# A change to a kernel

A Trainium2 kernel in raw Bass. Each change is traced through the code before it is run; then its result is given, and at the end why.

## The inputs

From the reference program:

~~~python
D_MODEL = 1024
BATCH = 1
SEQ = 512
DEPTH = 2
GRID_W = 64
CTX_LEN = 256
N_MIXERS = 2
HEAD_DIM = 64
NORM_EPS = 1e-6
ATTN_SCALE = HEAD_DIM ** -0.5
A_HEADS = 16
A_KV_HEADS = 4
A_GROUP = A_HEADS // A_KV_HEADS
A_WIDTH = A_HEADS * HEAD_DIM
A_KV_WIDTH = A_KV_HEADS * HEAD_DIM
A_IN = 2 * A_WIDTH + 2 * A_KV_WIDTH
ROPE_THETA = 10000.0
ROPE_AXIS_DIM = HEAD_DIM // 2
ROPE_HALF = ROPE_AXIS_DIM // 2
Q_BLOCK = 128
B_HEADS = 16
B_WIDTH = B_HEADS * HEAD_DIM
B_IN = 4 * B_WIDTH
WIN_R = 8
WIN_C = 16
N_A_LAYERS = (DEPTH + N_MIXERS - 1) // N_MIXERS
N_B_LAYERS = DEPTH // N_MIXERS
DEPTH_2 = 1
M_HEADS = 4
M_HEAD_DIM = 256
M_WIDTH = M_HEADS * M_HEAD_DIM
M_CHUNK = 64
CONV_WIDTH = 4
N_HEADS = 8
N_KV_GROUPS = 2
N_HPG = N_HEADS // N_KV_GROUPS
N_HEAD_DIM = 64
N_WIDTH = N_HEADS * N_HEAD_DIM
N_KV_WIDTH = N_KV_GROUPS * N_HEAD_DIM
CMP_BLOCK = 32
CMP_STRIDE = 16
CMP_HIDDEN = 128
SEL_BLOCK = 64
SEL_TOPK = 16
WINDOW = 512
ROPE_THETA_2 = 500000.0
ROPE_DIM = N_HEAD_DIM // 4
def setup_inputs(seed=0):
    out = dict(first_inputs(seed))
    for name, value in second_inputs(seed + 1).items():
        if name != "x":
            out[name + "_2"] = value
    return out
def setup_inputs(seed=0):
    import zlib
    import numpy as np
    out = dict(_drawn_inputs(seed))
    spreads = {}
    factors = {'ctx': 2.834,
     'norm_g': 8.0,
     'b_mod': 8.0,
     'a_q_norm_g': 8.0,
     'a_k_norm_g': 8.0,
     'b_rpb': 8.0,
     'final_norm_g': 2.75,
     'norm_g_2': 3.229,
     'conv_q_b_2': 64.0,
     'conv_k_b_2': 64.0,
     'b_igate_2': 200.0,
     'mh_norm_g_2': 6.322,
     'cmp_pos_k_2': 8.0,
     'cmp_w1_k_2': 3.198,
     'cmp_w2_k_2': 3.309,
     'cmp_pos_v_2': 7.344,
     'b_nsa_gate_2': 8.0}
    for name, (base, spread) in spreads.items():
        noise = np.random.default_rng([zlib.crc32(name.encode()), seed]).standard_normal(out[name].shape)
        drawn = base * np.exp(spread * noise) if base else spread * noise
        out[name] = __import__('jax').numpy.asarray(drawn.astype(out[name].dtype))
    for name, factor in factors.items():
        out[name] = (out[name] * factor).astype(out[name].dtype)
    return out
~~~

## The kernel

This version passes the check below. Parts that the changes do not touch are left out, as marked.

~~~python
from contextlib import ExitStack
from dataclasses import dataclass
import numpy as np
import concourse.bass as bass
from concourse import mybir
ALU = mybir.AluOpType
ACT = mybir.ActivationFunctionType
AX = mybir.AxisListType
F32 = mybir.dt.float32
I32 = mybir.dt.int32
F32R = mybir.dt.float32r
P = 128
T = 512
LC = 256
NT = T + LC
# ... lines 16 to 21 left out
FULL, XONLY = ((0, T), (T, NT)), ((0, T),)
# ... lines 23 to 69 left out
    def by(self, *key):
        c = self.count
        c.n += c.step
        assert self.value.setdefault(key, c.n) == c.n, key
        return c.sem, c.step
    def __call__(self, *key):
        return self.count.sem, self.value[key] if self.count.counted else 1
class Unwritten:
    def then_inc(self, sem, step):
        return self
    def nothing(self, *a, **k):
        return self
    wait_ge = matmul = transpose = activation = copy = mul = nothing
    tensor_tensor = tensor_scalar = scalar_tensor_tensor = tensor_copy = nothing
    tensor_reduce = reciprocal = memset = affine_select = tensor_tensor_scan = dma_start = nothing
class Waits:
    def __init__(self, eng):
        self.eng, self.passed = eng, {}
    def wait_ge(self, sem, value):
        if value > self.passed.get(id(sem), 0):
            self.passed[id(sem)] = value
            self.eng.wait_ge(sem, value)
# ... lines 92 to 105 left out
    def take(self, user, *release):
        g = self.groups[self.n % len(self.groups)]
        self.n += 1
        self.order.hold(user, g, *(release if isinstance(release[0], list) else [list(release)]))
        return g[0]
def build(nc, wu, vp, cc, cs1, xt, biasb, pos, out):
    ctx = ExitStack()
    with ctx:
# ... lines 114 to 129 left out
        CS = sb("CS", [P, 2 * T])
# ... lines 131 to 159 left out
        def bank(b, n=512):
            return PS[:, 512 * b:512 * b + n]
# ... lines 162 to 168 left out
        s_proj = signal("projected")
        s_zero, s_silu, s_cs32, s_half = signal("cs32_zero"), signal("silu"), signal("cs32"), signal("half")
        s_modmm, s_mrow, s_modtr, s_mod = signal("mod_sums"), signal("mod_row"), signal("mod_turned"), signal("mod")
# ... lines 172 to 179 left out
        s_qsq, s_qraw, s_qsum, s_qvar, s_qrs = (signal("query_" + n) for n in ("squares", "raw", "sums", "var", "rs"))
        s_qrot, s_qsin, s_qcos, s_qrope = (signal("query_" + n) for n in ("rotated", "sin", "cos", "roped"))
        s_tanh, s_gate = signal("gate_tanh"), signal("gate")
# ... lines 183 to 190 left out
        s_pad, s_cp, s_conv, s_cth, s_cv = (signal("conv_" + n) for n in ("pad", "copied", "summed", "tanh", "done"))
# ... lines 192 to 202 left out
        s_pcs, s_pc, s_pce, s_pct, s_pcT = (signal("cmp_" + n) for n in ("scores", "work", "exp", "turn", "turned"))
        s_nth, s_nz = signal("n_gate_tanh"), signal("n_gate")
        s_ga, s_wa, s_mg, s_gbt, s_wb, s_mgb, s_sum, s_fin = (signal("x_" + n) for n in ("ga", "wa", "merged_a", "gb", "wb", "merged_b", "merged", "final"))
        plan, before, last = [], {}, {}
        def do(*item):
            plan.append(item)
        class Order:
            @staticmethod
            def hold(user, group, *release):
                before[user] = [r for b in group for r in last.get(b, ())]
                for i, b in enumerate(group):
                    last[b] = list(release[i if len(release) > 1 else 0])
        def ring(*groups):
            return Ring(Order, *groups)
        def run(g):
            for _ in g:
                pass
# ... lines 220 to 244 left out
        def flush():
            quick[0] = True
            while pieces:
                tick()
            quick[0] = False
        class Unit:
            def __init__(self, *key):
                n = self.n = used[0]
                assert UNITS[n] == key, (UNITS[n], key)
                used[0] += 1
                self.plain = key[0] in PLAIN
                if not self.plain and n not in started:
                    split(n)
                while any(m <= n for m, _ in pieces):
                    tick()
            def done(self, ev, *key):
                unit_end[self.n] = (ev, key)
                if self.plain:
                    load(self.n + 2)
                split_ready()
        def unit_w(n, kk=8):
            return W[:, n % 2, :].rearrange("p (k f) -> p k f", k=kk)
        def pj(key, un, lo, hi, f0, phase, o, ks=range(8)):
            groups[key] = Group(key, un.n, False, lo, hi, f0, 128, phase, o)
            for k in ks:
                if k % 4 == 3:
                    tick()
                do("proj", key, k)
                yield (hi - lo) / 100
        def pjt(key, un, tile, phase, o):
# ... lines 275 to 277 left out
            for k in range(8):
                do("proj", key, k)
                yield 256 / 100
        modw, modps, modlast = {}, {}, [None, None]
        early = [AR[:, a:a + 2048] for a in (8448, 10496, 13056, 15104)]
# ... lines 283 to 289 stand in the diff
            modlast[b] = (l, u)
            do("mod_mm", l, u)
# ... lines 292 to 299 stand in the diff
            for u in us:
                un = Unit("mod", l, u)
                yield from mod_unit(l, u, pr, unit_w(un.n), (s_w[un.n % 2], (un.n,)), lambda: un.done(s_modmm, l, u))
        def early_unit(n, pr):
            w = early[n % 4].rearrange("p (k f) -> p k f", k=8)
            return mod_unit(0, EARLY[n], pr, w, (s_early[n % 4], (n,)), lambda: None)
# ... lines 306 to 322 left out
        def norm_sums(name, p, pr):
            norms[name].sums[p] = bank(pr.take(("nsum", name, p), (s_var, (name, p))))
            do("norm_sums", name, p)
        def close(name, p, pr):
            norm_sums(name, p, pr)
# ... lines 328 to 354 left out
        WIDE = ring((0, 1), (2, 3), (4, 5), (6, 7))
        ONE = ring(*[(i,) for i in range(8)])
        MODS = ring((2,), (3,))
# ... lines 358 to 361 left out
        mod = [smc(48).rearrange("p (f j) -> p f j", j=2) for _ in range(2)]
        FIRST = ring(*[(i,) for i in range(2, 8)])
# ... lines 364 to 378 left out
        def keys_rows(j, ks):
            lo, hi = FULL[j]
            for m in range(2):
                run(pj(("ak", m, j), un, lo, hi, 128 * m, "a", K4[m][:, lo:hi], ks))
# ... lines 383 to 385 left out
        next(first[0])
# ... lines 387 to 391 left out
        next(first[1])
        norm_sums("a", 1, FIRST)
        run(first[0])
        run(first[1])
# ... lines 396 to 434 left out
        C1, S1 = CS[:, 0:T], CS[:, T:2 * T]
        ksq, krr = [tmpS, PbA[0]], [PTbA[0], PTbA[1]]
        qtmp = [PbA[1] if pair == 0 else tmpS for pair in range(8)]
# ... lines 438 to 440 left out
        vr = ring((0,), (1,), (2,))
        def values(ss):
            for s in ss:
                o = bank(vr.take(("av", s), (s_av, (s,))))
                run(pjt(("av", s), unv, s, "a", o))
# ... lines 446 to 448 left out
        key_work = [lambda: do("a_key_sums"), lambda: [do("a_key_norm", m) for m in range(2)], lambda: [do("a_key_rope", m) for m in range(2)]]
        @dataclass
        class Step:
# ... lines 452 to 468 left out
            turn: object = None
# ... lines 470 to 472 left out
        BLOCK, PAUSE = -1, -2
        done_a, posted, ready_q, ready_z, aun = set(), set(), set(), set(), {}
        def until(cond):
            while not cond():
                yield BLOCK
        def chain(*gens):
            for g in gens:
                yield from g
        def attention(name, todo, S, TP, Pb, PTb, O, fill, work, after_pv, after_score=None):
            N = len(todo)
            debt = [0.0]
            def scores(n):
                s = steps[name, n] = todo[n][1]()
                s.pb, s.pt = [Pb[2 * (n % 2) + h] for h in range(2)], PTb
                s.turn = [[], []]
# ... lines 488 to 491 left out
                do("score_max", name, n, 0)
# ... lines 493 to 497 left out
                do("score_max", name, n, 1)
                do("score_exp", name, n, 1)
                do("score_norm", name, n, 0)
                if after_score:
                    after_score(n)
            def trans(n, h):
                s = steps[name, n]
                nt = s.n // 128
                for q0 in range(0, nt, 4):
                    on_act = (q0 == 0 and nt > 4) or (nt <= 4 and h == 1)
                    ev = s_turned_act if on_act else s_turned_dve
                    b = TP.take(("turn", name, n, h, q0), (ev, (name, n, h, q0)))
                    s.turn[h].append((q0, min(4, nt - q0), bank(b), on_act))
                do("turn", name, n, h)
            def outp(n):
                s = steps[name, n]
                if s.first or not s.final:
                    O.take(("pv", name, n), (s_post, (name, n if s.final else n + 1)))
                do("pv", name, n)
                after_pv(n)
            rate = work / (2 * sum(t[2] for t in todo))
            def fill_in(n):
                debt[0] = min(debt[0], 60) + (rate * todo[n][2] if n < N else 0)
                while debt[0] > 0:
                    x = next(fill, None)
# ... lines 523 to 525 left out
            for n in range(N + 2):
                if n < N:
                    while not todo[n][0]():
                        x = next(fill)
# ... lines 530 to 536 left out
                if n <= N:
                    fill_in(n)
                    if n:
                        trans(n - 1, 1)
                    if n < N:
                        do("score_norm", name, n, 1)
                    fill_in(n)
            run(fill)
        SA, TA = ring((0, 1, 2, 3)), ring((4,), (5,))
        OA, FA = ring((5,)), ring((6,), (7,))
# ... lines 547 to 578 stand in the diff
            for tile in range(6):
                def make(tile=tile):
                    l = [qT[pair % 2][64 * h:64 * h + 64, tile * 128:tile * 128 + 128] for h in range(2)]
                    spans, vs_ = (((0, T, 0), (T, NT, T)), range(6)) if tile < 4 else (((0, LC, T),), (4, 5))
# ... lines 583 to 587 left out
                out_.append((lambda tile=tile: pair in ready_q and (pair == 7 or tile == 0 or pair in ready_z), make,
                             1.0 if tile < 4 else 0.7))
            return out_
        def posted_a(n):
            s = steps["a", n]
            posted.add(s.pair)
            if s.tile == 5:
                done_a.add(s.pair)
        def parts_a(k):
            for j, (lo, hi) in enumerate(FULL):
                after = [(s_gated, ("a", j)) if k == 7 else (s_post, ("a", 6 * k + 5)), (s_proj, ("az", 7, 1))]
                parts("o", k, j, zT.at(k, lo, hi), after, "pool" if k % 2 == 0 else "dve")
        def begin_out(name, phase, part, done, pr):
            un = Unit(name, 0)
            led = {(m, 0): bank(pr.take((name, m, 0), (s_res, (name, m, 0)))) for m in (0, 1)}
            for k in range(10):
                if k < 7:
                    yield from until(lambda: k in done)
                    part(k)
                    yield 3 if k != 2 else PAUSE
                if k >= 3:
                    for m in (0, 1):
# ... lines 610 to 640 stand in the diff
        do("a_last_gate")
        residual = {}
        def out_proj(name, l, spans, perm, phase, stats, mods=()):
            mod_ = iter(())
            residual[name] = (l, perm)
            for u in range(4):
                if u == 0:
                    un, led = begun[name] if name in begun else (Unit(name, 0), {})
                    for j, (lo, hi) in enumerate(spans):
                        for m in (0, 1):
                            if (m, j) not in led:
                                led[m, j] = bank(LEAD.take((name, m, j), (s_res, (name, m, j))))
                                run(pj((name, m, j), un, lo, hi, 128 * m, phase, led[m, j], range(7)))
                else:
                    un = Unit(name, u)
                for m in (2 * u, 2 * u + 1):
                    for j, (lo, hi) in enumerate(spans):
                        if u == 0:
                            run(pj((name, m, j), un, lo, hi, 128 * m, phase, led[m, j], range(7, 8)))
                        else:
                            o = bank(ONE.take((name, m, j), (s_res, (name, m, j))))
                            run(pj((name, m, j), un, lo, hi, 128 * (m % 2), phase, o))
                        run(mod_)
# ... lines 664 to 667 left out
                un.done(s_proj, name, 2 * u + 1, len(spans) - 1)
                if u < len(mods):
                    mod_ = mod_units(mods[u][0], mods[u][1:], ONE)
                    next(mod_)
            run(mod_)
        LEAD = ring((2,), (3,))
        parts_a(7)
        norm("b", Arena(6144), X_CTX, [(s_post, ("a", 47))], lambda k, p: [(s_res, ("aout", k, p))])
        out_proj("aout", 0, FULL, False, "o", ["b"], MA[12:])
# ... lines 677 to 684 left out
        LED = ring(*[(b,) for b in range(2, 8) if b // 2 != b0 // 2][-3:])
# ... lines 686 to 705 left out
        def gen_b(a, pr):
            for m in (2 * a, 2 * a + 1):
                yield from until(lambda: m < 4 or m - 4 in pairs_b)
                un = Unit("bqk", m)
                todo = [(("bq", m), 0, T, 0, (s_bq, (m,))), (("bk", m, 0), 0, T, 128, (s_bk, (m, 0))), (("bk", m, 1), T, NT, 128, (s_bk, (m, 1)))]
                led = [bank(LED.take(g, rel)) for g, lo, hi, f0, rel in todo] if m == 0 else []
                if led:
                    for k in range(8):
                        for o, (g, lo, hi, f0, rel) in zip(led, todo):
                            run(pj(g, un, lo, hi, f0, "b", o, (k,)))
                for z, (g, lo, hi, f0, rel) in enumerate(todo):
                    if not led:
                        yield from pj(g, un, lo, hi, f0, "b", bank(pr.take(g, rel)))
                    do("b_query" if z == 0 else "b_key", *g[1:])
                    yield 3
                un.done(s_proj, "bk", m, 1)
            yield from until(lambda: a < 2 or 2 * a - 3 in pairs_b)
            un = Unit("bv", a)
            for s in range(6):
                o = bank(pr.take(("bv", a, s), (s_bv, (a, s))))
                yield from pjt(("bv", a, s), un, s, "b", o)
                do("b_value", a, s)
                yield 2
            un.done(s_proj, "bv", a, 5)
            do("b_value_cross", a)
            ready_b.add(a)
            yield 1
        def gen_z(a, pr):
            yield from until(lambda: not a or 2 * a - 1 in gated_b)
            un = Unit("bz", a)
            for m in (2 * a, 2 * a + 1):
                o = bank(pr.take(("bz", m), (s_gate, ("b", m))))
                yield from pj(("bz", m), un, 0, T, 128 * (m % 2), "b", o)
# ... lines 739 to 741 left out
                yield 3
            un.done(s_proj, "bz", 2 * a + 1)
# ... lines 744 to 830 left out
        un = Unit("gw")
# ... lines 832 to 922 left out
        rot, rotlast = {}, [None]
# ... lines 924 to 938 left out
        un = Unit("nc")
# ... lines 940 to 946 left out
        un = Unit("nk")
# ... lines 948 to 964 left out
        un = Unit("nv")
# ... lines 966 to 984 left out
        for u in range(2):
# ... lines 986 to 990 left out
                cps["turn", tile] = bank(TPC.take(("cmpt", tile), (s_pcT, (tile,))))
# ... lines 992 to 994 left out
            un.done(s_proj, "nz", tile)
# ... lines 996 to 1001 left out
        SC = ring((0, 1))
        TC = ring((2,), (3,))
        OC, FC = ring((4,)), ring((5,), (6,), (7,))
        wps = {}
        def gen_c():
            for j in range(4):
                un = Unit("ga", j)
                for m in range(2):
                    g = ("ga", j, m)
                    o = bank(FC.take(g, (s_ga, (j, m))))
                    yield from pj(g, un, 0, T, 128 * m, "h", o)
                    do("x_ga", j, m)
                un.done(s_proj, "ga", j, 1)
                un = Unit("wa", j)
                for m in range(2):
                    tick()
                    wps["wa", j, m] = (un.n, bank(FC.take(("wa", j, m), (s_mg, (j, m)))))
                    for k in range(8):
                        do("x_wa", j, m, k)
                        yield 9
                    do("x_merge_a", j, m)
                un.done(s_wa, j, 1)
        def steps_c(pair):
            out_ = []
            g = pair // 2
            for tile in range(4):
                for q_, (kk, vv) in enumerate(((ksd, vs_), (kwd, vw_))):
# ... lines 1029 to 1039 left out
        for j in range(4):
            un = Unit("gb", j)
            for m in range(2):
                g = ("gb", j, m)
                o = bank(ONE.take(g, (s_gbt, (2 * j + m,))))
                run(pj(g, un, 0, T, 128 * m, "h", o))
                do("x_gb", j, m)
            un.done(s_proj, "gb", j, 1)
        for jj in range(2):
            un = Unit("wb", jj)
# ... lines 1050 to 1056 left out
            un.done(s_wb, f)
# ... lines 1058 to 1064 left out
        def free(w, user):
            for ev, key in before[user]:
                w.wait_ge(*ev(*key))
# ... lines 1068 to 1078 left out
        def tensor(e, w):
            def proj(g, k):
                G = groups[g]
                if k == 0:
                    free(w, g)
# ... lines 1084 to 1096 left out
                    e.matmul(o, wh, xl, start=False, stop=False)
                    t = e.matmul(o, wl, xh, start=False, stop=(k == 7))
                if k == 7:
# ... lines 1100 to 1115 stand in the diff
                    t = e.matmul(o[:, 2 * q:2 * q + 2], mrow[b][:, 128 * q:128 * q + 128], c("pick"), start=True, stop=True)
                t.then_inc(*s_modtr.by(l, u))
            def norm_sums(name, p):
                N = norms[name]
                free(w, ("nsum", name, p))
# ... lines 1121 to 1126 left out
            def rbroad(name, i):
                if i == 0:
                    free(w, {"a": "RA", "b": "RB", "c": "R1", "d": "R2", "e": "RE"}[name])
# ... lines 1130 to 1138 left out
            def a_key_norm(m):
# ... lines 1140 to 1146 left out
            def a_key_rope(m):
                w.wait_ge(*s_kn(m))
                e.matmul(K4[m][:, 0:T], c("p1"), krr[m][:, 0:T], start=True, stop=True).then_inc(*s_krot.by(m))
            def a_query_sums(pair):
                free(w, ("aqs", pair))
                w.wait_ge(*s_qsq(pair, 1))
# ... lines 1153 to 1159 stand in the diff
            def score(name, n):
                s = steps[name, n]
                free(w, ("score", name, n))
# ... lines 1163 to 1169 left out
            def turn(name, n, h):
                s = steps[name, n]
                for (q0, m, o, on_act) in s.turn[h]:
                    free(w, ("turn", name, n, h, q0))
# ... lines 1174 to 1177 left out
            def pv(name, n):
                s = steps[name, n]
                if ("pv", name, n) in before:
                    free(w, ("pv", name, n))
# ... lines 1182 to 1193 left out
                for h in range(2):
                    for (q0, m, o, on_act) in s.turn[h]:
# ... lines 1196 to 1201 left out
            def m_gates():
                free(w, "gw")
# ... lines 1204 to 1212 left out
            def m_gate_col(x):
                free(w, ("gcol", x))
# ... lines 1215 to 1231 left out
            def m_exp(hd):
                free(w, ("mE", hd))
                w.wait_ge(*s_nM())
                e.matmul(mps["E", hd], selv[0:4, hd, :], nM, start=True, stop=True).then_inc(*s_eb.by(hd))
            def m_qk(hd, j):
                free(w, ("mqk", hd, j))
# ... lines 1238 to 1242 left out
            def m_num(hd, m):
                free(w, ("mnum", hd, m))
# ... lines 1245 to 1249 left out
            def m_den(hd):
                free(w, ("mden", hd))
# ... lines 1252 to 1256 left out
            def m_var(hd):
                free(w, ("mvar", hd))
# ... lines 1259 to 1264 left out
            def m_scale(hd):
                free(w, ("mhb", hd))
# ... lines 1267 to 1271 left out
            def n_rotate(key):
                src, (ev, k), dst, o, prev = rot[key]
                free(w, ("nrot", key))
                w.wait_ge(*ev(*k))
                e.matmul(o, c("p2"), src, start=True, stop=True).then_inc(*s_nrot.by(key))
            def n_hidden(m):
                n, o = w1[m]
                free(w, ("w1", m))
# ... lines 1280 to 1284 left out
            def n_cmp_out():
                free(w, ("w2", 0))
                w.wait_ge(*s_hid(0))
                e.matmul(w2o[0][:, 0:62], v("w2k"), hid[0][:, 0:62], start=True, stop=True).then_inc(*s_w2.by(0))
                free(w, ("w2", 1))
# ... lines 1290 to 1293 left out
            def cmp(tile):
                free(w, ("cmp", tile))
# ... lines 1296 to 1303 left out
            def cmp_turn(tile):
                free(w, ("cmpt", tile))
                w.wait_ge(*s_pc(tile, "p"))
                for g in range(2):
                    t = e.transpose(cps["turn", tile][:, 128 * g:128 * g + 128], pc[tile % 2][:, 128 * g:128 * g + 128], c("id"))
                t.then_inc(*s_pct.by(tile))
            def x_wa(j, m, k):
                n, o = wps["wa", j, m]
                if k == 0:
                    free(w, ("wa", j, m))
# ... lines 1314 to 1318 left out
            def x_wb(f):
                n, j, m, o = wps["wb", f]
                free(w, ("wb", f))
                w.wait_ge(*s_w[n % 2](n))
                w.wait_ge(*s_post("c", 31))
                for k in range(4):
# ... lines 1325 to 1331 stand in the diff
        def scalar(e, w):
            def silu():
                w.wait_ge(*s_v())
                e.activation(cs, v("c"), ACT.Silu).then_inc(*s_silu.by())
            def split(n, q):
# ... lines 1337 to 1341 left out
                e.copy(WH[:, PART[n], a:z], W[:, n % 2, a:z]).then_inc(*s_wh.by(n, q))
            def mod_row(l, u):
                wt, by, b, prev = modw[l, u]
# ... lines 1345 to 1351 stand in the diff
                await_all(w, N.source(k, p))
                await_all(w, N.first)
                if k > 2:
# ... lines 1355 to 1358 left out
            def scale_ctx(l):
# ... lines 1360 to 1362 left out
                e.copy(Rc, Rb[:, T:NT]).then_inc(*s_rc.by(l))
            def scale(l, k):
# ... lines 1365 to 1367 left out
                e.activation(H.at(k, 0, T), hb.at(k, 0, T), ACT.Identity, bias=mod[l][:, k, 0:1]).then_inc(*s_xh.by(phase, k, 0))
            def scale_ctx_k(l, k):
                a, Rb, rb, perm, hb, phase, first = scaled[l]
                w.wait_ge(*s_scaled_ctx(l, k))
                e.copy(H.at(k, T, NT), hb.at(k, T, NT)).then_inc(*s_xh.by(phase, k, 1))
            def parts(phase, k, j):
                src, after = partsrc[phase, k, j]
                lo, hi = FULL[j]
                await_all(w, after)
                e.copy(H.at(k, lo, hi), src).then_inc(*s_xh.by(phase, k, j))
# ... lines 1378 to 1381 left out
            def a_key_rope(m):
                w.wait_ge(*s_krope(m))
                for kv in (0, 1):
                    for po in (0, 64):
                        t = e.copy(kd[po:po + 64, 2 * m + kv, :], krr[m][64 * kv:64 * kv + 64, :])
                t.then_inc(*s_kd.by(m))
            def a_query_raw(pair, j):
                lo, hi = FULL[j]
                w.wait_ge(*s_proj("aq", pair, j))
                await_all(w, [(s_qrope, (pair - 1,))] if pair > 1 else [(s_krope, (0,)), (s_krope, (1,))] if pair else H_A)
                e.activation(qtmp[pair][:, lo:hi], groups["aq", pair, j].out[:, 0:hi - lo], ACT.Square).then_inc(*s_qsq.by(pair, j))
            def a_gate(pair, j):
                lo, hi = FULL[j]
                w.wait_ge(*s_proj("az", pair, j))
# ... lines 1396 to 1398 left out
                e.activation(z, groups["az", pair, j].out[:, 0:hi - lo], ACT.Tanh, scale=0.5).then_inc(*s_tanh.by("a", pair, j))
            def score_exp(name, n, h):
                s, i = steps[name, n], 2 * n + h
                w.wait_ge(*s_neg(name, n, h))
                if n >= 2:
                    for (q0, m, o, on_act) in steps[name, n - 2].turn[h]:
# ... lines 1405 to 1409 left out
            def turn(name, n, h):
                s = steps[name, n]
                for (q0, m, o, on_act) in s.turn[h]:
                    if on_act:
# ... lines 1414 to 1416 left out
                        e.copy(s.pt[h][:, q0 * 128:(q0 + m) * 128], o[:, 0:m * 128]).then_inc(*s_turned_act.by(name, n, h, q0))
# ... lines 1418 to 1421 left out
            def b_value(a, s):
                w.wait_ge(*s_proj("bv", a, s))
                await_all(w, b_free(2 * a + 1))
                e.copy(vB[a % 2][:, s, :], groups["bv", a, s].out[:, 0:256]).then_inc(*s_bv.by(a, s))
# ... lines 1426 to 1431 left out
            def m_gates():
# ... lines 1433 to 1436 left out
                e.copy(grow[64:96, :], gwo[64:96, 0:T]).then_inc(*s_gr.by())
            def conv(key, hd, m):
# ... lines 1439 to 1450 left out
                e.copy(upad[b][:, 3:3 + T], o)
# ... lines 1452 to 1490 left out
            def m_num(hd, m):
# ... lines 1492 to 1494 left out
                e.copy(num[m], mps["num", hd, m]).then_inc(*s_num.by(hd, m))
# ... lines 1496 to 1510 left out
            def n_cmp_in(m):
                w.wait_ge(*s_proj("nc", m))
                e.copy(kx[m], groups["nc", m].out).then_inc(*s_kx.by(m))
            def n_key_raw(m):
                w.wait_ge(*s_proj("nk", m))
                e.copy(kxr[m], groups["nk", m].out).then_inc(*s_kr.by(m))
# ... lines 1517 to 1519 left out
            def n_key(s):
                w.wait_ge(*s_nrope(("k", s)))
                kdst = (ksd, kwd)[s]
                for g in range(2):
                    for po in (0, 64):
                        t = e.copy(kdst[po:po + 64, g, :], kxr[s][64 * g:64 * g + 64, :])
# ... lines 1526 to 1533 left out
            def cmp_turn(tile):
                w.wait_ge(*s_pct(tile))
                e.copy(pcT[:, :, 128 * tile:128 * tile + 128], cps["turn", tile][:, 0:256].rearrange("p (g n) -> p g n", g=2)).then_inc(*s_pcT.by(tile))
# ... lines 1537 to 1546 left out
            program(e, w, dict(silu=silu, split=split, mod_row=mod_row, square=square, scale_ctx=scale_ctx, scale_ctx_k=scale_ctx_k, scale=scale,
                               parts=parts, a_key_raw=a_key_raw, a_key_rope=a_key_rope, a_query_raw=a_query_raw, a_gate=a_gate, score_exp=score_exp,
                               turn=turn, b_query=b_query, b_value=b_value, b_gate=b_gate, m_gates=m_gates, conv=conv, table=table,
# ... lines 1550 to 1552 left out
        def vector(e, w):
# ... lines 1554 to 1559 left out
                    a, z, d = 512 * q, 512 * q + 512, PART[n]
                    w.wait_ge(*s_wh(n, q))
                    e.tensor_tensor(WL[:, d, a:z], W[:, n % 2, a:z], WH[:, d, a:z].bitcast(F32), ALU.subtract).then_inc(*s_wl_dve.by(n, q))
            def mod_tr(l, u):
# ... lines 1564 to 1570 stand in the diff
                if k:
                    w.wait_ge(*s_sq(name, k, p))
                    if k > 1:
                        w.wait_ge(*s_acc(name, k - 1, p))
# ... lines 1575 to 1595 left out
            def scale(l, k):
                a, Rb, rb, perm, hb, phase, first = scaled[l]
                if k % 2 == 0:
                    w.wait_ge(*s_mod(l, k // 2))
                    w.wait_ge(*s_mod(l, 4 + k // 2))
                    e.tensor_scalar(a[:, k:k + 2, :], mod[l][:, 8 + k:10 + k, :], 1.0, None, ALU.add).then_inc(*s_gain.by(l, k))
# ... lines 1602 to 1613 left out
            def scale_low(l, k):
                a, Rb, rb, perm, hb, phase, first = scaled[l]
                w.wait_ge(*s_xh(phase, k, 0))
                e.scalar_tensor_tensor(out=L.at(k, 0, T), in0=hb.at(k, 0, T), scalar=mod[l][:, k, 0:1],
                                       in1=H.at(k, 0, T).bitcast(F32), op0=ALU.add, op1=ALU.subtract).then_inc(*s_xl_dve.by(phase, k, 0))
            def parts(phase, k, j):
                if part_by[phase, k, j] == "dve":
                    lo, hi = FULL[j]
# ... lines 1622 to 1632 left out
            def a_key_norm(m):
                w.wait_ge(*s_kb(m))
                e.scalar_tensor_tensor(out=krr[m], in0=krr[m], scalar=8.0, in1=K4[m][:, 0:NT], op0=ALU.mult, op1=ALU.mult).then_inc(*s_kn.by(m))
            def a_key_rope(m):
                w.wait_ge(*s_krot(m))
                w.wait_ge(*s_cs())
                e.tensor_tensor(ksq[m][:, 0:T], K4[m][:, 0:T], S1, ALU.mult).then_inc(*s_ksin.by(m))
# ... lines 1640 to 1642 left out
            def a_query_raw(pair, j):
                lo, hi = FULL[j]
                w.wait_ge(*s_qsq(pair, j))
                await_all(w, [(s_score, ("a", 6 * pair - 7, 1))] if pair >= 2 else H_A)
                e.tensor_scalar(qT[pair % 2][:, lo:hi], groups["aq", pair, j].out[:, 0:hi - lo], v("aqg"), None, ALU.mult).then_inc(*s_qraw.by(pair, j))
            def a_query_sums(pair):
                w.wait_ge(*s_qsum(pair))
# ... lines 1650 to 1659 stand in the diff
            def a_gate(pair, j):
                lo, hi = FULL[j]
                w.wait_ge(*s_tanh("a", pair, j))
                z = zT.at(pair, lo, hi) if pair < 7 else tmpS[:, lo:hi]
                e.scalar_tensor_tensor(out=z, in0=z, scalar=1.0, in1=groups["az", pair, j].out[:, 0:hi - lo], op0=ALU.add, op1=ALU.mult).then_inc(*s_gate.by("a", pair, j))
            def a_last_gate():
                w.wait_ge(*s_post("a", 47))
                w.wait_ge(*s_gate("a", 7, 1))
                for j, (lo, hi) in enumerate(FULL):
                    e.tensor_tensor(zT.at(7, lo, hi), zT.at(7, lo, hi), tmpS[:, lo:hi], ALU.mult).then_inc(*s_gated.by("a", j))
            def score_max(name, n, h):
# ... lines 1671 to 1691 left out
            def score_norm(name, n, h):
# ... lines 1693 to 1697 left out
            def turn(name, n, h):
                s = steps[name, n]
                for (q0, m, o, on_act) in s.turn[h]:
# ... lines 1701 to 1705 left out
            def pv(name, n):
                s = steps[name, n]
                cols = slice(128 * s.tile, 128 * s.tile + 128)
                if name == "a":
# ... lines 1710 to 1712 left out
                    if s.pair < 7:
                        w.wait_ge(*s_gate("a", s.pair, 1))
# ... lines 1715 to 1726 left out
            def residual_(name, m, j):
                l, perm = residual[name]
                lo, hi = FULL[j]
# ... lines 1730 to 1734 left out
                if l is not None:
                    w.wait_ge(*s_mod(l, 8 + m // 2))
                e.scalar_tensor_tensor(out=xv, in0=yv, scalar=0.5 if l is None else mod[l][:, 16 + m, j:j + 1], in1=xv,
                                       op0=ALU.mult, op1=ALU.add).then_inc(*s_res.by(name, m, j))
            def b_key(m, j):
                lo, hi = FULL[j]
# ... lines 1741 to 1750 left out
            def b_gate(m):
                w.wait_ge(*s_tanh("b", m))
                z = zsc[m % 2]
                e.scalar_tensor_tensor(out=z, in0=z, scalar=1.0, in1=groups["bz", m].out, op0=ALU.add, op1=ALU.mult).then_inc(*s_gate.by("b", m))
            def b_gated(m):
                w.wait_ge(*s_gate("b", m))
# ... lines 1757 to 1867 left out
            def n_rotate(key):
                src, by, dst, o, prev = rot[key]
# ... lines 1870 to 1897 left out
            def n_value(s):
                w.wait_ge(*s_proj("nv", s))
                await_all(w, M_DONE)
                for q, dst in enumerate((vs_, vw_)):
# ... lines 1902 to 1945 left out
                w.wait_ge(*s_rb("e", 3))
                for k in range(KC):
                    e.scalar_tensor_tensor(out=xT.at(k, 0, T), in0=xT.at(k, 0, T), scalar=v("fg2", k, k + 1), in1=RE, op0=ALU.mult, op1=ALU.mult).then_inc(*s_fin.by(k))
# ... lines 1949 to 1955 stand in the diff
                               n_cmp_out=n_cmp_out, n_value=n_value, cmp=cmp, n_gate=n_gate, x_merge_a=x_merge_a, x_wb=x_wb, final=final))
        def gpsimd(e, w):
            def silu():
# ... lines 1959 to 1975 left out
            def scale_ctx_k(l, k):
# ... lines 1977 to 1983 left out
                e.tensor_scalar(h, h, a[:, k, 1:2], mod[l][:, k, 1:2], ALU.mult, ALU.add).then_inc(*s_scaled_ctx.by(l, k))
                w.wait_ge(*s_xh(phase, k, 1))
                e.tensor_tensor(L.at(k, T, NT), h, H.at(k, T, NT).bitcast(F32), ALU.subtract).then_inc(*s_xl_pool.by(phase, k, 1))
            def parts(phase, k, j):
                if part_by[phase, k, j] == "pool":
                    lo, hi = FULL[j]
# ... lines 1990 to 1994 left out
            def a_key_rope(m):
                w.wait_ge(*s_krot(m))
                w.wait_ge(*s_cs())
                e.tensor_tensor(krr[m][:, 0:T], krr[m][:, 0:T], C1, ALU.mult).then_inc(*s_kcos.by(m))
            def a_query_sums(pair):
# ... lines 2000 to 2006 stand in the diff
            def score_norm(name, n, h):
                s, i = steps[name, n], 2 * n + h
                x = s.pb[h][:, 0:s.n]
# ... lines 2010 to 2015 left out
            def m_gates():
# ... lines 2017 to 2039 left out
            def n_rotate(key):
                src, (ev, k), dst, o, prev = rot[key]
                w.wait_ge(*s_nrot(key))
                await_all(w, M_DONE)
                e.tensor_tensor(dst, src, C2, ALU.mult).then_inc(*s_ncos.by(key))
            def n_zero():
                await_all(w, M_DONE)
# ... lines 2047 to 2053 stand in the diff
                e.dma_start(V[:, :], vp).then_inc(*s_v.by())
                for i in range(2):
                    e.dma_start(XX[:, 2048 * i:2048 * i + 2048], xt[:, 2048 * i:2048 * i + 2048]).then_inc(*s_x[i].by(i))
                e.dma_start(C[:, :], cc).then_inc(*s_c.by())
# ... lines 2058 to 2167 left out
    cut = lambda w, x, y: cols(np.concatenate([w[:, x:x + 128], w[:, y:y + 128]], 1))[0]
# ... lines 2169 to 2250 left out
~~~

## The check

Each version is built for the chip and then run in the instruction-level simulator with its race detector on. The run must end, and the outputs must be finite and agree with the reference within bounds. A version can fail by a data race, a semaphore race, a deadlock, NaN or inf, wrong values, a read of memory that it has not written, or a refusal by the build. The simulator fills memory that was never written with NaN and refuses most reads of bytes that still belong to an earlier tile.

## Change 1, to the kernel above

~~~diff
--- before.py
+++ after.py
@@ -283,7 +283,7 @@
         mrow = [AR[:, ASZ - 256 * (i + 1):ASZ - 256 * i] for i in range(2)]
         modn = [0]
         def mod_unit(l, u, pr, w, loaded_by, done):
-            i1 = pr.take(("modmm", l, u), (s_mrow, (l, u)))
+            modps[l, u] = bank(pr.take(("mod", l, u), (s_mod, (l, u))))
             b = modn[0] % 2
             modn[0] += 1
             modw[l, u] = (w, loaded_by, b, modlast[b])
@@ -292,8 +292,6 @@
             done()
             do("mod_row", l, u)
             yield -2
-            i2 = pr.take(("modtr", l, u), (s_mod, (l, u)))
-            modps[l, u] = (bank(i1), bank(i2))
             do("mod_tr", l, u)
             yield -2
         def mod_units(l, us, pr):
@@ -547,32 +545,33 @@
         O5 = PS[:, 2816:2944]
         MA = [(0, i) for i in range(8, 12)] + [(1, i) for i in range(12)]
         aqps, azps = {}, {}
-        def gen_aq(pair, pr, ride=iter(())):
-            yield from until(lambda: pair < 2 or pair - 2 in done_a)
-            aun[pair] = un = Unit("aqz", pair)
-            for j, (lo, hi) in enumerate(FULL):
-                o = bank(pr.take(("aq", pair, j), (s_qraw, (pair, j))))
-                yield from pj(("aq", pair, j), un, lo, hi, 0, "a", o)
-                do("a_query_raw", pair, j)
-                next(ride, None)
-                yield PAUSE
+        def query_group(pair, j, pr):
+            if j == 0:
+                aun[pair] = Unit("aqz", pair)
+            lo, hi = FULL[j]
+            o = bank(pr.take(("aq", pair, j), (s_qraw, (pair, j))))
+            yield from pj(("aq", pair, j), aun[pair], lo, hi, 0, "a", o)
+            do("a_query_raw", pair, j)
+        def query_sums(pair, pr):
             aqps[pair, "sums"] = bank(pr.take(("aqs", pair), (s_qvar, (pair,))))
             do("a_query_sums", pair)
-            yield PAUSE
+        def query_turn(pair, pr):
             aqps[pair, "rot"] = bank(pr.take(("aqr", pair), (s_qsin, (pair,))))
+            do("a_query_turn", pair)
+        def query_rope(pair):
             do("a_query_rope", pair)
             ready_q.add(pair)
-            yield PAUSE
-        def gen_az(pair, pr, ride=iter(())):
-            un = aun[pair]
-            for j, (lo, hi) in enumerate(FULL):
-                o = bank(pr.take(("az", pair, j), (s_gate, ("a", pair, j))))
-                yield from pj(("az", pair, j), un, lo, hi, 128, "a", o)
-                do("a_gate", pair, j)
-                next(ride, None)
-                yield PAUSE
-            ready_z.add(pair)
-            un.done(s_proj, "az", pair, 1)
+        def gate_group(pair, j, pr, between=None):
+            lo, hi = FULL[j]
+            o = bank(pr.take(("az", pair, j), (s_gate, ("a", pair, j))))
+            for k in range(8):
+                yield from pj(("az", pair, j), aun[pair], lo, hi, 128, "a", o, (k,))
+                if k == 4 and between:
+                    between()
+            do("a_gate", pair, j)
+            if j:
+                ready_z.add(pair)
+                aun[pair].done(s_proj, "az", pair, 1)
         def steps_a(pair):
             out_ = []
             kv = pair // 2
@@ -610,31 +609,60 @@
                         yield from pj((name, m, 0), un, 0, T, 128 * m, phase, led[m, 0], (k - 3,))
             begun[name] = un, led
         begun = {}
+        units_, riding = iter(MA[:12]), [iter(())]
+        def ride_mm():
+            for l, u in units_:
+                riding[0] = mod_units(l, (u,), FA)
+                next(riding[0])
+                return
+        def ride_tr():
+            next(riding[0], None)
+            riding[0] = iter(())
         def fill_a():
-            riding = iter(MA[:12])
-            def ride():
-                for l, u in riding:
-                    return mod_units(l, (u,), FA)
-                return iter(())
-            for pair in range(8):
-                if pair:
-                    yield from gen_aq(pair, FA, ride())
-                yield from gen_az(pair, FA, ride())
+            yield from gate_group(0, 0, FA)
+            yield PAUSE
+            yield from gate_group(0, 1, FA)
+            ride_mm()
+            yield PAUSE
+            for pair in range(1, 8):
+                yield from until(lambda: pair < 2 or pair - 2 in done_a)
+                yield from query_group(pair, 0, FA)
+                ride_tr()
+                yield PAUSE
+                yield from query_group(pair, 1, FA)
+                if pair < 7:
+                    ride_mm()
+                    yield PAUSE
+                    yield from gate_group(pair, 0, FA, lambda: query_sums(pair, FA))
+                    ride_tr()
+                    yield PAUSE
+                    yield from gate_group(pair, 1, FA, lambda: query_turn(pair, FA))
+                    ride_mm()
+                    query_rope(pair)
+                    yield PAUSE
+            yield PAUSE
+            query_sums(7, FA)
+            yield PAUSE
+            query_turn(7, FA)
+            yield PAUSE
+            query_rope(7)
+            yield from gate_group(7, 0, FA)
+            yield PAUSE
+            yield from gate_group(7, 1, FA)
+            yield PAUSE
             yield from begin_out("aout", "o", parts_a, done_a, FA)
-        aq0 = gen_aq(0, vr)
-        def to_pause(g):
-            while next(g) != PAUSE:
-                pass
         values((0, 1))
         key_work[0]()
         values((2,))
         key_work[1]()
-        to_pause(aq0), to_pause(aq0)
+        run(query_group(0, 0, vr))
+        run(query_group(0, 1, vr))
         key_work[2]()
         values((3,))
-        to_pause(aq0)
+        query_sums(0, vr)
         values((4,))
-        run(aq0)
+        query_turn(0, vr)
+        query_rope(0)
         values((5,))
         unv.done(s_proj, "av", 5)
         attention("a", [s for pair in range(8) for s in steps_a(pair)], SA, TA, PbA, PTbA, OA, fill_a(), (8 * 15 * (T + LC) + 14 * T) / 100 + 7 * 3, posted_a)
@@ -1100,16 +1128,15 @@
                     t.then_inc(*s_proj.by(*g))
             def mod_mm(l, u):
                 wt, (ev, key), b, prev = modw[l, u]
-                o = modps[l, u][0]
-                free(w, ("modmm", l, u))
+                o = modps[l, u]
+                free(w, ("mod", l, u))
                 w.wait_ge(*ev(*key))
                 w.wait_ge(*s_cs32())
                 for k in range(8):
                     t = e.matmul(o[32 * (k % 4):32 * (k % 4) + 32, 0:256], cs32[:, k, :], wt[:, k, :], start=(k < 4), stop=(k >= 4))
                 t.then_inc(*s_modmm.by(l, u))
             def mod_tr(l, u):
-                o, b = modps[l, u][1], modw[l, u][2]
-                free(w, ("modtr", l, u))
+                o, b = modps[l, u][:, 256:260], modw[l, u][2]
                 w.wait_ge(*s_c())
                 w.wait_ge(*s_mrow(l, u))
                 for q in range(2):
@@ -1153,7 +1180,7 @@
                 for i in range(6):
                     t = e.matmul(aqps[pair, "sums"][:, 2 * i:2 * i + 2], qtmp[pair][:, i * 128:i * 128 + 128], c("ind"), start=True, stop=True)
                 t.then_inc(*s_qsum.by(pair))
-            def a_query_rope(pair):
+            def a_query_turn(pair):
                 free(w, ("aqr", pair))
                 w.wait_ge(*s_qraw(pair, 1))
                 e.matmul(aqps[pair, "rot"], c("p1"), qT[pair % 2][:, 0:T], start=True, stop=True).then_inc(*s_qrot.by(pair))
@@ -1325,7 +1352,7 @@
                     t = e.matmul(o, unit_w(n)[:, 4 * j + k, 128 * m:128 * m + 128], nz[:, k, :], start=(k == 0), stop=(k == 3))
                 t.then_inc(*s_wb.by(f))
             program(e, w, dict(proj=proj, mod_mm=mod_mm, mod_tr=mod_tr, norm_sums=norm_sums, rbroad=rbroad, a_key_sums=a_key_sums,
-                               a_key_norm=a_key_norm, a_key_rope=a_key_rope, a_query_sums=a_query_sums, a_query_rope=a_query_rope,
+                               a_key_norm=a_key_norm, a_key_rope=a_key_rope, a_query_sums=a_query_sums, a_query_turn=a_query_turn,
                                score=score, turn=turn, pv=pv, m_gates=m_gates, m_gate_col=m_gate_col, m_exp=m_exp, m_qk=m_qk,
                                m_num=m_num, m_den=m_den, m_var=m_var, m_scale=m_scale, n_rotate=n_rotate, n_hidden=n_hidden,
                                n_cmp_out=n_cmp_out, cmp=cmp, cmp_turn=cmp_turn, x_wa=x_wa, x_wb=x_wb))
@@ -1345,7 +1372,7 @@
                 w.wait_ge(*s_modmm(l, u))
                 if prev:
                     w.wait_ge(*s_modtr(*prev))
-                e.copy(mrow[b], modps[l, u][0][:, 0:256]).then_inc(*s_mrow.by(l, u))
+                e.copy(mrow[b], modps[l, u][:, 0:256]).then_inc(*s_mrow.by(l, u))
             def square(name, k, p):
                 N = norms[name]
                 lo, hi = 128 * N.parts[p][0], 128 * N.parts[p][1]
@@ -1564,7 +1591,7 @@
                 w.wait_ge(*s_modtr(l, u))
                 w.wait_ge(*s_v())
                 bm = v("bm%d" % l, 2 * u, 2 * u + 2).unsqueeze(2).broadcast_to([P, 2, 2])
-                e.tensor_tensor(mod[l][:, 2 * u:2 * u + 2, :], modps[l, u][1][:, 0:4].rearrange("p (f j) -> p f j", j=2), bm, ALU.add).then_inc(*s_mod.by(l, u))
+                e.tensor_tensor(mod[l][:, 2 * u:2 * u + 2, :], modps[l, u][:, 256:260].rearrange("p (f j) -> p f j", j=2), bm, ALU.add).then_inc(*s_mod.by(l, u))
             def square(name, k, p):
                 N = norms[name]
                 lo, hi = 128 * N.parts[p][0], 128 * N.parts[p][1]
@@ -1650,10 +1677,11 @@
                 if pair >= 2:
                     w.wait_ge(*s_exp("a", 6 * pair - 7, 1))
                 e.tensor_scalar(st[pair % 2].rearrange("p i h -> p (i h)"), aqps[pair, "sums"][:, 0:12], 1.0, 64 * EPS, ALU.mult, ALU.add).then_inc(*s_qvar.by(pair))
+            def a_query_turn(pair):
+                w.wait_ge(*s_qrot(pair))
+                e.tensor_tensor(qtmp[pair][:, 0:T], aqps[pair, "rot"], S1, ALU.mult).then_inc(*s_qsin.by(pair))
             def a_query_rope(pair):
                 q = qT[pair % 2]
-                w.wait_ge(*s_qrot(pair))
-                e.tensor_tensor(qtmp[pair][:, 0:T], aqps[pair, "rot"], S1, ALU.mult).then_inc(*s_qsin.by(pair))
                 w.wait_ge(*s_qsin(pair))
                 w.wait_ge(*s_qcos(pair))
                 e.tensor_tensor(q[:, 0:T], q[:, 0:T], qtmp[pair][:, 0:T], ALU.add).then_inc(*s_qrope.by(pair))
@@ -1949,7 +1977,7 @@
             program(e, w, dict(silu=silu, split=split, mod_tr=mod_tr, square=square, norm_rs=norm_rs, norm2_rs=norm2_rs, rbroad=rbroad,
                                scale=scale, scale_low=scale_low, parts=parts, a_key_raw=a_key_raw, a_value=a_value, a_key_sums=a_key_sums,
                                a_key_norm=a_key_norm, a_key_rope=a_key_rope, a_query_raw=a_query_raw, a_query_sums=a_query_sums,
-                               a_query_rope=a_query_rope, a_gate=a_gate, a_last_gate=a_last_gate, score_max=score_max, score_norm=score_norm, turn=turn, pv=pv,
+                               a_query_turn=a_query_turn, a_query_rope=a_query_rope, a_gate=a_gate, a_last_gate=a_last_gate, score_max=score_max, score_norm=score_norm, turn=turn, pv=pv,
                                residual=residual_, b_key=b_key, b_value_cross=b_value_cross, b_gate=b_gate, b_gated=b_gated, norm2=norm2,
                                m_gate_col=m_gate_col, m_gates_done=m_gates_done, conv=conv, table=table, m_decay=m_decay, m_value=m_value,
                                m_gate=m_gate, m_qk=m_qk, m_den=m_den, m_var=m_var, m_scale=m_scale, n_rotate=n_rotate, n_blocks=n_blocks,
@@ -2000,7 +2028,7 @@
                 sv = st[pair % 2].rearrange("p i h -> p (i h)")
                 w.wait_ge(*s_qvar(pair))
                 e.tensor_tensor(sv, sv, mhalf, ALU.pow).then_inc(*s_qrs.by(pair))
-            def a_query_rope(pair):
+            def a_query_turn(pair):
                 q = qT[pair % 2]
                 w.wait_ge(*s_qrot(pair))
                 e.tensor_tensor(q[:, 0:T], q[:, 0:T], C1, ALU.mult).then_inc(*s_qcos.by(pair))
@@ -2047,7 +2075,7 @@
                 e.memset(kcd, 0.0).then_inc(*s_n0.by(0))
                 e.memset(VBD, 0.0).then_inc(*s_n0.by(1))
             program(e, w, dict(silu=silu, split=split, scale_ctx_k=scale_ctx_k, norm_rs=norm_rs, norm2_rs=norm2_rs, parts=parts, a_key_sums=a_key_sums,
-                               a_key_rope=a_key_rope, a_query_sums=a_query_sums, a_query_rope=a_query_rope, score_norm=score_norm, m_gates=m_gates,
+                               a_key_rope=a_key_rope, a_query_sums=a_query_sums, a_query_turn=a_query_turn, score_norm=score_norm, m_gates=m_gates,
                                table=table, m_decay=m_decay, m_exp=m_exp, m_var=m_var, m_scale=m_scale, n_rotate=n_rotate, n_zero=n_zero))
         def sync(e, w):
             def first_loads():
~~~

### Trace

1. The diff, hunk by hunk.
   - `mod_unit`: one `pr.take(("mod", l, u), (s_mod, (l, u)))` replaces two takes (`modmm` released by `s_mrow`, `modtr` released by `s_mod`). `modps[l, u]` becomes one bank.
   - `gen_aq`/`gen_az` become `query_group`, `query_sums`, `query_turn`, `query_rope` and `gate_group`; the last has a `between` callback after k == 4. Those that take a bank use ring FA (banks 6 and 7), or `vr` for pair 0's query groups, sums and turn.
   - `fill_a` is rewritten with `ride_mm`/`ride_tr`, and the pair 0 preamble is rewritten.
   - Tensor: `mod_mm` frees on `("mod", l, u)`. `mod_tr` writes columns 256:260 of the same bank with no `free`. `a_query_rope` is renamed `a_query_turn`.
   - Scalar and vector: `mod_row` reads 0:256 and vector `mod_tr` reads 256:260.
   - Vector `a_query_rope` is split in two, gpsimd is renamed, and the dicts are updated.

2. Do sums and turned columns sharing a bank damage each other? `mod_mm` issues k = 0..3 with `start=True`, one in each 32-partition quadrant, and then k = 4..7 accumulate in the same quadrants. The Trainium skill's PSUM page says a first matmul clears bits over the bank and the quadrants it writes, so each quadrant keeps its own group. `mod_tr` then writes 256:258 and 258:260 with `start=True, stop=True`. This clears bits but not data, and neither group continues.

3. Can PE write 256:260 while scalar still reads 0:256 of that bank? PE does `w.wait_ge(*s_mrow(l, u))`, which is incremented by the copy `e.copy(mrow[b], modps[l, u][:, 0:256])`. The read is complete by then. Vector waits `s_modtr(l, u)` before it reads 256:260. That pair is ordered, and no bank collision arises inside a unit.

4. The bank's lifetime is longer now. Previously the sums bank came free at `s_mrow`, which needs nothing further from PE after `mod_mm`. Now it comes free only at `s_mod(l, u)`, incremented by vector `mod_tr` after `s_modtr(l, u)`, which PE's own `mod_tr` increments. So any PE user of that bank must come after `do("mod_tr", l, u)` in the plan. The question for each ring is whether anything takes the bank between the two.

5. Pair 0 preamble on `vr` (banks 0, 1, 2). Query groups, sums, values and turn are taken in the previous order. No mod unit uses `vr`. The releases `s_qraw`, `s_qvar` and `s_qsin` each come from an item planned before the bank's next use. This part is in order.

6. `out_proj` with ONE (8 banks): `next(mod_)` plans mm and row, then `run(mod_)` after the next group plans the turn. At most one take separates them in an 8-bank ring. Users of MODS and FIRST stand largely in omitted lines. Nothing is concluded about those.

7. Weight unit order under `Unit`'s assertion. The old order was aqz0, mod0, aqz1, mod1, mod2, aqz2. The new `fill_a` gives mod0 after gate(0,1), aqz1 in `query_group(1, 0)`, mod1 after query(1,1), mod2 after gate(1,1), then aqz2. The keys keep their order, and the twelve rides end in pair 6 in both. The assertion is satisfied.

8. FA by hand. `g = self.groups[self.n % len(self.groups)]` alternates the banks unconditionally.
   - take 0: az(0,0), bank 6.
   - take 1: az(0,1), bank 7.
   - take 2: `ride_mm`, U0 = first of MA, bank 6. Its previous release is `s_gate("a",0,0)`, planned earlier.
   - take 3: aq(1,0), bank 7. Then `ride_tr` plans `mod_tr` for U0.
   - take 4: aq(1,1), bank 6. It waits `s_mod(U0)`, and its `mod_tr` is already planned.
   - take 5: `ride_mm`, U1, bank 7. It waits `s_qraw(1,0)`, already planned. `last[7]` becomes `s_mod(U1)`.
   - take 6: az(1,0), bank 6. It waits `s_qraw(1,1)`, already planned.
   - After k = 4 of az(1,0), `between()` calls `query_sums(1, FA)`, take 7, bank 7. `before[("aqs", 1)]` is therefore `[(s_mod, U1)]`.

9. Is `mod_tr` for U1 planned before take 7's user? `ride_mm` advances the generator only to its first `yield -2`, after `do("mod_row", l, u)`. The next advance is `ride_tr()`, which stands after `yield from gate_group(pair, 0, FA, lambda: query_sums(pair, FA))` has finished. `query_sums` has no yield, so its `do("a_query_sums", pair)` lands between proj k = 4 and k = 5. PE's order is mod_mm(U1), proj az(1,0) k 0..4, a_query_sums(1), proj k 5..7, and only later mod_tr(U1), with score, turn and pv items interleaved.

10. Follow PE into `a_query_sums(1)`. `free(w, ("aqs", pair))` executes `w.wait_ge(*ev(*key))` on `s_mod(U1)`. That value comes from vector `mod_tr(U1)`, which waits `s_modtr(U1)`, which comes from PE's `mod_tr(U1)` behind the blocked wait. PE's sequencer does not get past its own wait, and the Trainium skill's tensor engine page allows only weight loads to be pulled ahead of matmuls, never a later matmul. The cycle is closed: PE waits on vector and vector waits on PE.

11. Could another event satisfy the wait? `s_mod` gets increments only from `mod_tr` units, and `by` assigns U1 a distinct value when counted. Earlier units reach only lower values, and later units sit behind the same block on PE. The `Waits` cache skips a wait only if an equal or higher value has passed, which U1's has not. The body of `program` is omitted; each engine is read as emitting the plan in order, as the waits assume.

12. Second half of pair 1, for completeness. az(1,1) takes bank 6, turn takes 7, and the next ride takes 6 after `a_gate` is planned. Those are sound. `query_rope` on vector waits `s_qsin` and `s_qcos`, both planned in `query_turn`. Every later pair with an active ride repeats step 8: mod and sums are two takes apart in a two-bank ring.

13. Operands: 256:260 is fp32 inside a 512-column bank, and the renamed handlers appear in all three dicts. No build refusal is visible, and no unordered access comes ahead of the block. The fault depends on program order alone, so it is met on every schedule at the first ride of pair 1's query. The forecast is a deadlock at `a_query_sums(1)` on the tensor engine, waiting on `s_mod` of the second riding unit.

Verdict before the run: it deadlocks (chance of passing: 4 in 100).

### Result

The version deadlocked.

~~~text
DeadlockException: Deadlock detected!
simulate(): machine quiescent with 18 timeline(s) still parked — deadlock:
  core 0 I-12184: parked on SemWait { wait: SyncWait { sync_type: semaphore, id: 162, ant_name: Some("query_sums"), wait_mode: sem_ge_imm, wait_value: Some(2), wait_reg: None }, receive_overhead_ns: 7 }
  core 0 I-15763: parked on SemWait { wait: SyncWait { sync_type: semaphore, id: 163, ant_name: Some("query_var"), wait_mode: sem_ge_imm, wait_value: Some(2), wait_reg: None }, receive_overhead_ns: 35 }
  core 0 I-17007: parked on SemWait { wait: SyncWait { sync_type: semaphore, id: 119, ant_name: Some("w_low_pool"), wait_mode: sem_ge_imm, wait_value: Some(10), wait_reg: None }, receive_overhead_ns: 0 }
[cut]
~~~

## Trying a fix

Step 10 found it. In the message, `query_sums` at 2 is pair 1's `s_qsum`, which the blocked tensor engine never raises; `query_var` at 2 waits behind it. The text is cut before any `s_mod` line. The repair must plan `mod_tr` before `query_sums` takes its bank.

~~~diff
--- before.py
+++ after.py
@@ -634,6 +634,5 @@
                     ride_mm()
                     yield PAUSE
-                    yield from gate_group(pair, 0, FA, lambda: query_sums(pair, FA))
-                    ride_tr()
+                    yield from gate_group(pair, 0, FA, lambda: (ride_tr(), query_sums(pair, FA)))
                     yield PAUSE
                     yield from gate_group(pair, 1, FA, lambda: query_turn(pair, FA))
~~~

`mod_tr` of the riding unit now precedes `a_query_sums` on every engine, so `s_mod` can arrive. It needs only `s_mrow`, planned earlier, and writes the other FA bank than the open gate group. The remaining FA takes of pairs 1 to 7 each wait on an item planned before them. The remaining risk is a second fault later in the reordered query work or in left-out lines, which this deadlock hid. Chance of passing: 85 in 100.

The patched version passed the check.

The run confirms the cure: `mod_tr` now reaches the tensor engine before the sums that need its bank. Corrections: "must plan" is too strong, since a different bank for the sums, or the old release of the bank at `s_mrow`, would also break this cycle (neither was run); "on every engine" means tensor and vector; "only `s_mrow`" omits `s_c`. The patched version was not run on a chip.

## Why change 1 failed

The deciding rule, from the code, is that a bank's release must not need a later instruction of the engine that waits on it. Before the change, `s_mrow` released the sums bank without later tensor work of that unit, and the second bank was taken right before `do("mod_tr", l, u)`. A chip would hang too (not run): the Trainium skill's tensor engine page keeps matmuls in program order.

The trace in hindsight. Steps 8 to 10 decided it, and they hold. The vector engine's own `a_query_sums(1)` also stands in the plan before its `mod_tr(U1)`, so that engine parks on `s_qsum` at 2, as the message shows. The recount agrees: both plans use their twelve rides by pair 6, and the eight takes of each of pairs 1 to 5 return the banks to the same positions, so pairs 2 to 6 would meet the same wait. Step 6 left MODS and FIRST open on omitted lines; the patched version leaves those paths unchanged and passes, so the checker found no fault there. Step 10's reading rests on the omitted `program` emitting plan order, which fits both runs. No second fault appeared.

To carry over. When two buffer takes are merged into one with a later release, list the waiting engine's plan between take and release, and check round the ring that no other user of that slot waits for the release, on an engine that the release still needs, before the instruction the release depends on. Takes made by callbacks inside another group count too.
